# A change to a kernel

A Trainium2 kernel in raw Bass. Each change is traced through the code before it is run; then its result is given, and at the end why.

## The inputs

From the reference program:

~~~python
D_MODEL = 1024
BATCH = 1
SEQ = 1024
DEPTH = 2
DEC_BATCH = 8
DEC_SEQ = 1
PAST_LEN = 1024
PAGE_SIZE = 128
S5_WIDTH = D_MODEL // 2
S5_GROUP = 16
S5_GROUPS = S5_WIDTH // S5_GROUP
S5_STATE = 64
MLSTM_WIDTH = D_MODEL - S5_WIDTH
MLSTM_HEAD_DIM = 128
MLSTM_HEADS = MLSTM_WIDTH // MLSTM_HEAD_DIM
MLSTM_CHUNK = 64
ATT_HEAD_DIM = 128
ATT_HEADS = D_MODEL // ATT_HEAD_DIM
ATT_KV_HEADS = 2
ATT_GROUP = ATT_HEADS // ATT_KV_HEADS
ATT_WIDTH = ATT_HEADS * ATT_HEAD_DIM
IDX_HEADS = 8
IDX_DIM = 64
TOPK_MAX = 256
Q_BLOCK = 128
D_FF = 4 * D_MODEL
EPS = 1e-6
IN0_SIZES = (S5_WIDTH, MLSTM_WIDTH, MLSTM_WIDTH, MLSTM_WIDTH, MLSTM_WIDTH, MLSTM_HEADS, MLSTM_HEADS)
IN1_SIZES = (ATT_WIDTH, ATT_KV_HEADS * ATT_HEAD_DIM, ATT_KV_HEADS * ATT_HEAD_DIM, IDX_HEADS * IDX_DIM, IDX_DIM, IDX_HEADS)
IN0_WIDTH = sum(IN0_SIZES)
IN1_WIDTH = sum(IN1_SIZES)
kernel_name = "hybrid_s5_mlstm_dsa_decoder_step"
~~~

The reference program's inputs, by name, type and shape:

~~~text
x_prompt: float32 [1, 1024, 1024]
x_sample: float32 [8, 1, 1024]
state_s5_re: float32 [8, 32, 64]
state_s5_im: float32 [8, 32, 64]
state_mlstm_c: float32 [8, 4, 128, 128]
state_mlstm_n: float32 [8, 4, 128]
state_mlstm_m: float32 [8, 4]
cache_k: float32 [80, 128, 2, 128]
cache_v: float32 [80, 128, 2, 128]
cache_kidx: float32 [80, 128, 64]
page_table: int32 [8, 8]
norm_mix: float32 [2, 1024]
norm_mlp: float32 [2, 1024]
norm_final: float32 [1024]
w_in0: float32 [1024, 2568]
s5_lam_re: float32 [32, 64]
s5_lam_im: float32 [32, 64]
s5_log_dt: float32 [32]
s5_b_re: float32 [32, 64, 16]
s5_b_im: float32 [32, 64, 16]
s5_c_re: float32 [32, 16, 64]
s5_c_im: float32 [32, 16, 64]
s5_d: float32 [512]
w_glu: float32 [512, 512]
b_glu: float32 [512]
b_igate: float32 [4]
b_fgate: float32 [4]
w_out0: float32 [1024, 1024]
w_in1: float32 [1024, 2120]
w_out1: float32 [1024, 1024]
w_up: float32 [2, 1024, 4096]
w_down: float32 [2, 4096, 1024]
~~~

## The kernel

This version passes the check below. Parts that the changes do not touch are left out, as marked.

~~~python
import math
from contextlib import ExitStack
import concourse.bass as bass
import concourse.mybir as mybir
F32 = mybir.dt.float32
F32R = mybir.dt.float32r
I32 = mybir.dt.int32
ALU = mybir.AluOpType
ACT = mybir.ActivationFunctionType
AX_X = mybir.AxisListType.X
P = 128
D = 1024
KT = D // P
T = 1024
B = 8
N = T + B
CHUNKS = 3
CH = N // CHUNKS
# ... lines 19 to 25 left out
SC = 8
NC = T // SC
# ... lines 28 to 32 left out
DH = 128
# ... lines 34 to 48 left out
        self.sem = ctx.enter_context(nc.semaphore(name))
        self.base = 0
    def at(self, n):
        return n + self.base
    def passed(self, n):
        self.base += n
class Tiles:
    pass
class Machine:
    def __init__(self, ctx, nc, ins, outs):
# ... lines 59 to 65 left out
        self.inv_rms = sb("inv_rms", [P, N])
# ... lines 67 to 82 left out
        def signal(name):
            return Signal(ctx, nc, name)
        self.w_loaded0 = signal("w_loaded0")
        self.w_loaded1 = signal("w_loaded1")
        self.unit_done = signal("unit_done")
        self.set_free = signal("set_free")
# ... lines 89 to 101 left out
        self.x_back = signal("x_back")
        self.evac_a = signal("evac_a")
        self.evac_b = signal("evac_b")
        self.pe_a = signal("pe_a")
        self.pe_b = signal("pe_b")
        self.pe_c = signal("pe_c")
        self.pe_d = signal("pe_d")
        self.pe_e = signal("pe_e")
        self.act_a = signal("act_a")
        self.act_b = signal("act_b")
        self.act_c = signal("act_c")
        self.act_d = signal("act_d")
        self.act_e = signal("act_e")
        self.turned = signal("turned")
        self.applied = signal("applied")
        self.outer_done = signal("outer_done")
        self.key_alone = signal("key_alone")
        self.smp_keys = signal("smp_keys")
        self.smp_turned = signal("smp_turned")
        self.smp_rows = signal("smp_rows")
        self.smp_sum = signal("smp_sum")
        self.norms_in = signal("norms_in")
        self.state_out = signal("state_out")
        self.stage_in = [signal(f"stage_in{i}") for i in range(4)]
        self.dve_a = signal("dve_a")
        self.dve_b = signal("dve_b")
# ... lines 128 to 133 stand in the diff
        self.dma_a = signal("dma_a")
        self.dma_b = signal("dma_b")
        self.dma_c = signal("dma_c")
        self.dma_d = signal("dma_d")
        self.dma_e = signal("dma_e")
        self.dma_f = signal("dma_f")
        self.dma_g = signal("dma_g")
        self.dma_h = signal("dma_h")
        self.ring_out = [signal("ring_out0"), signal("ring_out1")]
        self.side_done = signal("side_done")
        self.side_free = [signal("side_free0"), signal("side_free1")]
        self.e_set = signal("e_set")
        self.u_clear = signal("u_clear")
        self.u_in = signal("u_in")
        self.k_out = signal("k_out")
        self.mt_in = signal("mt_in")
        self.scanned = signal("scanned")
        self.turned_back = signal("turned_back")
        self.s0_placed = signal("s0_placed")
        self.o_gated = signal("o_gated")
        self.y_out = signal("y_out")
        self.fin_set = signal("fin_set")
        self.page_in = [signal(f"page_in{b}") for b in range(B)]
    def tile(self, stack, name, shape, side="left"):
        return stack.enter_context(self.nc.sbuf_tensor(f"{name}{self.layer}", shape, F32, side=side))
def place_wide(m, name="proj", rows=20):
    m.proj = m.tile(m.right, name, [P, rows, N], side="right")
# ... lines 161 to 208 left out
def token_cols(n):
    return slice(n * CH, (n + 1) * CH)
def phase_load_x(m):
    nc = m.nc
    place_wide(m, "x_rows")
    x_tok = m.proj[:, 0:KT, 0:T]
    x_smp = m.proj[0:B, 8, 0:D]
    sq = m.proj[:, 9, 0:D]
    ssq = m.row_stat[:, 0]
    w_in = m.ins["w_in0"].rearrange("(k p) n -> p k n", p=P)
    with nc.Block() as block:
# ... lines 220 to 270 left out
        def _(dve):
            V = nc.vector
            V.memset(m.inv_rms[:, 0:1], 0.0).then_inc(m.set_free.sem, 2)
            V.memset(m.inv_rms[:, 1:2], 0.0).then_inc(m.unit_done.sem, 2)
            V.memset(m.inv_rms[:, 2:3], 0.0).then_inc(m.w_split.sem, 2)
# ... lines 276 to 285 left out
    m.unit_done.passed(2)
# ... lines 287 to 303 left out
def split_unit(pool, m, slot, j):
    w_loaded = m.w_loaded1 if slot else m.w_loaded0
    pool.wait_ge(w_loaded.sem, w_loaded.at(16 * j + 16))
    pool.wait_ge(m.unit_done.sem, m.unit_done.at(2 * j + slot - 1))
# ... lines 308 to 315 left out
        last = m.nc.gpsimd.tensor_tensor(parts(lo[:, k]), x[:, k], hi[:, k], ALU.subtract)
    return last
def product_parts(nc, out, w_hi, w_lo, x_hi, x_lo, first, last):
    for n, (w, x) in enumerate(((w_hi, x_hi), (w_hi, x_lo), (w_lo, x_hi))):
        for c in range(CHUNKS):
            ins = nc.tensor.matmul(out[c], parts(w), parts(x[:, token_cols(c)]), start=first and n == 0,
                                   stop=last and n == 2)
    return ins
def unit_matmuls(pe, m, slot, j, x_hi, x_lo, ready=None):
    banks = [m.ps[3 * slot + c][:, 0:CH] for c in range(CHUNKS)]
    pe.wait_ge(m.w_split.sem, m.w_split.at(2 * j + slot + 1))
    pe.wait_ge(m.set_free.sem, m.set_free.at(2 * j + slot + 1))
    for k in range(KT):
        if ready:
            ready(k)
        last = product_parts(m.nc, banks, m.w_hi[:, slot, k, :], m.w_lo[:, slot, k, :], x_hi[:, k], x_lo[:, k],
                             k == 0, k == KT - 1)
    last.then_inc(m.unit_done.sem, 1)
def units_passed(m, n):
    m.w_loaded0.passed(16 * (n // 2))
    m.w_loaded1.passed(16 * (n // 2))
    for s in (m.unit_done, m.set_free, m.w_split):
# ... lines 338 to 340 left out
def low_tile(dve, m, x_hi, x_lo, gain, k, before=0):
# ... lines 342 to 344 left out
def square_tile(act, m, k, before=0):
    if k >= 3:
        act.wait_ge(m.sq_used.sem, m.sq_used.at(before * (KT - 1) + k - 2))
    m.nc.scalar.activation(m.sq[k % 2] if k else m.inv_rms[:], m.resid[:, k, :], ACT.Square).then_inc(m.sq_done.sem, 1)
def add_square(dve, m, k, before=0):
    dve.wait_ge(m.sq_done.sem, m.sq_done.at(before * KT + k + 1))
    if k:
        dve.drain()
        m.nc.vector.tensor_tensor(m.inv_rms[:], m.inv_rms[:], m.sq[k % 2], ALU.add).then_inc(m.sq_used.sem, 1)
# ... lines 354 to 358 left out
def last_tile_act(act, m, gain):
# ... lines 360 to 362 left out
    m.nc.scalar.activation(m.inv_rms[:], m.inv_rms[:], ACT.Sqrt).then_inc(m.inv_done.sem, 1)
def last_tile_dve(dve, m, gain):
    low_tile(dve, m, m.x_hi, m.x_lo, gain, KT - 1)
    add_square(dve, m, KT - 1)
    for c in range(CHUNKS):
        dve.wait_ge(m.ssq_done.sem, m.ssq_done.at(c + 1))
        ins = m.nc.vector.tensor_scalar(m.inv_rms[:, token_cols(c)], m.ps[6 + c % 2][:, 0:CH], 1.0 / D, EPS, ALU.mult, ALU.add)
# ... lines 370 to 372 left out
    m.nc.vector.reciprocal(m.inv_rms[:], m.inv_rms[:]).then_inc(m.mean_set.sem, 1)
    dve.wait_ge(m.inv_done.sem, m.inv_done.at(1))
def first_units(pe, m):
    nc = m.nc
    tile_ready = norm_ready(pe, m)
    def ready(k):
        if k == KT - 2:
            pe.wait_ge(m.sq_used.sem, m.sq_used.at(KT - 1))
            for c in range(CHUNKS):
                if c == 2:
                    pe.wait_ge(m.mean_part.sem, m.mean_part.at(1))
                nc.tensor.matmul(m.ps[6 + c % 2][:, 0:CH], m.ones[:], m.inv_rms[:, token_cols(c)], start=True, stop=True
# ... lines 385 to 395 left out
def tile_final(eng, m, u):
    eng.wait_ge(m.set_free.sem, m.set_free.at(u + 3))
# ... lines 398 to 400 left out
        self.at = 0
# ... lines 402 to 418 left out
    at = a.at
# ... lines 420 to 456 left out
def side_schedule():
    at = {}
# ... lines 459 to 466 left out
    for b, slot in enumerate(((11, 6), (12, 1), (12, 6), (13, 3), (15, 5), (16, 0), (16, 4), (17, 1))):
        put(*slot, "swap_in", b)
    for b, slot in enumerate(((12, 3), (13, 0), (13, 5), (14, 0), (16, 2), (16, 7), (17, 4), (17, 7))):
        put(*slot, "swap_out", b)
    for i, slot in enumerate(((14, 4), (14, 6), (15, 0), (15, 1), (15, 2), (17, 2), (17, 5), (17, 6), (18, 1), (18, 4),
# ... lines 472 to 479 left out
    return at, order, {task: n for n, task in enumerate(order)}
def phase_in0(m):
# ... lines 482 to 499 left out
    def bank(*task):
# ... lines 501 to 513 left out
    with nc.Block() as block:
# ... lines 515 to 540 left out
        def _(sp):
            def load(u):
                load_unit(sp, m, u % 2, u // 2, w_in[:, :, u * P:u * P + P])
            def store(u):
                if u < 16:
                    sp.wait_ge(m.set_free.sem, m.set_free.at(u + 3))
                else:
                    sp.wait_ge(m.o_gated.sem, m.o_gated.at(u - 15))
                dst = m.s5_dram[u * P:(u + 1) * P] if u < 4 else m.ml_dram[:, u - 4]
                sp.dma_start(dst, m.ring[u % 2][:]).then_inc(m.ring_out[u % 2].sem, 16)
# ... lines 551 to 554 left out
            for part, name in enumerate(("re", "im")):
# ... lines 556 to 558 left out
            for at, name in enumerate(("re", "im", "re")):
                sp.dma_start(s.s0_rows[:, :, GS * at:GS * at + GS],
                             m.ins["state_s5_" + name].rearrange("(a b) g s -> (b g) a s", a=2)).then_inc(m.dma_c.sem, 16)
            for part, name in enumerate(("re", "im")):
# ... lines 563 to 567 left out
            with nc.allow_non_contiguous_dma("16 bytes a row"):
# ... lines 569 to 578 left out
            for slot in range(2):
                sp.wait_ge(m.ring_out[slot].sem, m.ring_out[slot].at(16 * units // 2))
        @block.tensor
        def _(pe):
# ... lines 583 to 588 left out
            def lam():
                begin("lam", 0)
                pe.wait_ge(m.dma_a.sem, m.dma_a.at(80))
                for part in range(2):
                    last = nc.tensor.transpose(bank("lam", 0)[:, G * part:G * part + G], s.lam_rows[:, part, :],
                                               m.ident[0:G, 0:G])
                last.then_inc(m.side_done.sem, 1)
            def s0():
                begin("s0", 0)
                pe.wait_ge(m.dma_c.sem, m.dma_c.at(48))
                for turned in range(2):
                    for a in range(2):
                        last = nc.tensor.transpose(bank("s0", 0)[:, P * (2 * turned + a):P * (2 * turned + a) + P],
                                                   s.s0_rows[:, a, GS * turned:GS * turned + P], m.ident[:])
                last.then_inc(m.side_done.sem, 1)
            def c(part):
                begin("c", part)
                pe.wait_ge(m.dma_b.sem, m.dma_b.at(64))
                for t in range(4):
                    last = nc.tensor.transpose(bank("c", part)[:, P * t:P * t + P], s.c_rows[:, part, t, :], m.ident[:])
                last.then_inc(m.side_done.sem, 1)
            def et(i):
                begin("et", i)
                pe.wait_ge(m.e_set.sem, m.e_set.at(i + 1))
                for n in range(QUAD):
                    last = nc.tensor.transpose(bank("et", i)[:, P * n:P * n + P], s.e[:, QUAD * i + n], m.ident[:])
                last.then_inc(m.side_done.sem, 1)
            def k(half):
                begin("k", half)
                pe.wait_ge(m.e_set.sem, m.e_set.at(G // QUAD))
                for n in range(G // 2):
                    g = half * (G // 2) + n
                    last = nc.tensor.matmul(bank("k", half)[:, GC * n:GC * n + GC], s.e[:, g], s.ct0[:, g], start=True, stop=True)
                last.then_inc(m.side_done.sem, 1)
            def m1(i):
# ... lines 624 to 627 left out
                for n, g in enumerate(range(*tri[i])):
                    last = nc.tensor.matmul(bank("m1", i)[:, UW * n:UW * n + UW], s.et[:, g], s.u[:, g], start=True, stop=True)
                last.then_inc(m.side_done.sem, 1)
            def swap_in(b):
                begin("swap_in", b)
                both_freed(pe, "m1", (QUAD * b + QUAD - 1) // 3)
                nc.tensor.matmul(bank("swap_in", b).rearrange("p (g n) -> p g n", g=QUAD), s.swap, s.bp[:, quad(b), 1:1 + NC],
                                 start=True, stop=True).then_inc(m.side_done.sem, 1)
            def swap_out(b):
                begin("swap_out", b)
                pe.wait_ge(m.scanned.sem, m.scanned.at(b + 1))
                nc.tensor.matmul(bank("swap_out", b).rearrange("p (g n) -> p g n", g=QUAD), s.swap, s.bp[:, quad(b), 1:1 + NC],
                                 start=True, stop=True).then_inc(m.side_done.sem, 1)
            def y(i):
# ... lines 642 to 646 left out
                for n, g in enumerate(range(*tri[i])):
                    out = bank("y", i)[:, YW * n:YW * n + YW]
# ... lines 649 to 651 left out
            def final(_):
                begin("fin", 0)
                pe.wait_ge(m.turned_back.sem, m.turned_back.at(G // QUAD))
                out = bank("fin", 0)
# ... lines 656 to 673 left out
            for u in range(2, units):
                def beside(step, u=u):
                    for kind, i in side_at.get((u, step), ()):
# ... lines 677 to 679 left out
            pe.wait_ge(m.set_free.sem, m.set_free.at(units + 1))
            for step in range(KT):
                last = product_parts(nc, [m.ps[chunk][0:36, 0:CH] for chunk in range(CHUNKS)], m.last_hi[:, step],
                                     m.last_lo[:, step], m.x_hi[:, step], m.x_lo[:, step], step == 0, step == KT - 1)
            last.then_inc(m.pe_a.sem, 1)
        @block.scalar
        def _(act):
# ... lines 687 to 698 left out
            def load_u():
                act.wait_ge(m.ring_out[0].sem, m.ring_out[0].at(32))
                act.wait_ge(m.ring_out[1].sem, m.ring_out[1].at(32))
                act.wait_ge(m.u_clear.sem, m.u_clear.at(1))
                for step in range(SC):
                    rows = slice(P - GC * step - GC, P - GC * step)
                    act.dma_start(s.u[rows, :, 0:NC], by_channel[:, :, NC * step:NC * step + NC]).then_inc(m.u_in.sem, 16)
                act.dma_start(s.u[P - GC:P, :, NC + 1:YW], by_channel[:, :, T:N]).then_inc(m.u_in.sem, 16)
                act.dma_start(s.u[0:GC, :, YW:UW], by_channel[:, :, T:N]).then_inc(m.u_in.sem, 16)
            def et(i):
                done(act, "et", i)
                nc.scalar.copy(s.et[:, quad(i)].rearrange("p g n -> p (g n)"), bank("et", i)).then_inc(free("et", i), 1)
            def k(half):
                done(act, "k", half)
                nc.scalar.copy(s.kall[:, half * (G // 2):(half + 1) * (G // 2)].rearrange("p g c -> p (g c)"),
                               bank("k", half)[:, 0:G // 2 * GC]).then_inc(free("k", half), 1)
# ... lines 715 to 721 left out
            def m1(i):
                done(act, "m1", i)
                g0, g1 = tri[i]
                nc.scalar.copy(s.bp[:, g0:g1, 1:BW], bank("m1", i)[:, 0:UW * (g1 - g0)].rearrange("p (g n) -> p g n", n=UW)
# ... lines 726 to 730 left out
            def y(i):
                done(act, "y", i)
                g0, g1 = tri[i]
                nc.scalar.copy(s.u[:, g0:g1, 0:YW], bank("y", i)[:, 0:YW * (g1 - g0)].rearrange("p (g n) -> p g n", n=YW)
                               ).then_inc(free("y", i), 1)
                for half in range(2):
                    g = slice(half * (G // 2), (half + 1) * (G // 2))
                    if g0 < g.stop <= g1:
                        both_freed(act, "y", i)
                        for step in range(SC):
                            act.dma_start(y_channel[:, g, NC * step:NC * step + NC], s.u[GC * step:GC * step + GC, g, 0:NC]
                                          ).then_inc(m.y_out.sem, 16)
                        act.dma_start(y_channel[:, g, T:N], s.u[0:GC, g, NC + 1:YW]).then_inc(m.y_out.sem, 16)
            def final(_):
                done(act, "fin", 0)
                out = bank("fin", 0)
                nc.scalar.copy(fin[0:G, 0:P], out[0:G, 0:P])
                nc.scalar.copy(fin[:, P:3 * P], out[:, P:3 * P]).then_inc(m.fin_set.sem, 1)
                act.wait_ge(m.fin_set.sem, m.fin_set.at(1))
                for part, name in enumerate(("re", "im")):
# ... lines 751 to 755 left out
            def gate(u):
                act.wait_ge(m.set_free.sem, m.set_free.at(u + 3))
# ... lines 758 to 760 left out
            for u in range(2, units):
                for step in range(KT):
                    for kind, i in side_at.get((u, step), ()):
# ... lines 764 to 770 left out
        def _(dve):
# ... lines 772 to 782 left out
            V.tensor_copy(m.inv_rms[:, 0:512], m.ps[6][:])
            V.tensor_copy(m.inv_rms[:, 512:T], m.ps[7][:]).then_inc(m.evac_a.sem, 1)
            dve.wait_ge(m.mean_part.sem, m.mean_part.at(2))
            V.tensor_copy(m.inv_rms[:, T:N], m.ps[6][:, 0:B]).then_inc(m.evac_a.sem, 1)
            V.drain()
            def evac(u):
                dve.wait_ge(m.unit_done.sem, m.unit_done.at(u + 1))
                if u >= 2:
                    dve.wait_ge(m.ring_out[u % 2].sem, m.ring_out[u % 2].at(16 * (u // 2)))
                out = m.ring[u % 2]
                for c in range(CHUNKS):
                    src, r, dst = m.ps[3 * (u % 2) + c][:, 0:CH], m.inv_rms[:, token_cols(c)], out[:, token_cols(c)]
                    if u < 4:
                        w = CH // SC if c < 2 else NC - 2 * (CH // SC)
                        c0 = c * (CH // SC)
                        if c == 2:
                            V.tensor_tensor(out[:, T:N], src[:, SC * w:CH], r[:, SC * w:CH], ALU.mult)
                        dst = out[:, 0:T].rearrange("p (s c) -> p c s", s=SC)[:, c0:c0 + w, :]
                        src, r = (t[:, 0:SC * w].rearrange("p (c s) -> p c s", s=SC) for t in (src, r))
                    last = V.tensor_tensor(dst, src, r, ALU.mult)
                last.then_inc(m.set_free.sem, 1)
# ... lines 804 to 815 left out
            def angles():
                done(dve, "lam", 0)
                V.tensor_copy(s.lam, bank("lam", 0)[:, 0:2 * G].rearrange("p (a g) -> p a g", a=2)).then_inc(free("lam", 0), 1)
# ... lines 819 to 897 left out
            def samples():
                done(dve, "s0", 0)
                rows = bank("s0", 0).rearrange("p (t b g) -> p t b g", t=2, b=B)
# ... lines 901 to 942 left out
            def c_first():
                done(dve, "c", 0)
                done(dve, "c", 1)
                rows = [bank("c", part).rearrange("p (g c) -> p g c", g=G) for part in range(2)]
# ... lines 947 to 952 left out
            def c_quad(i):
                rows = [bank("c", part).rearrange("p (g c) -> p g c", g=G)[:, quad(i)] for part in range(2)]
# ... lines 955 to 992 left out
            def rotate(b):
# ... lines 994 to 996 left out
                V.tensor_tensor(t, bank("swap_in", b).rearrange("p (g n) -> p g n", g=QUAD), table_quad(1, b), ALU.mult
# ... lines 998 to 1004 left out
                for g in range(QUAD * b, QUAD * b + QUAD):
                    row = s.bp[:, g, 1:1 + NC]
                    last = V.tensor_tensor_scan(row, s.size[:, g:g + 1].to_broadcast([P, NC]), row, 0.0, ALU.mult, ALU.add)
                last.then_inc(m.scanned.sem, 1)
            def rotate_back(b):
# ... lines 1010 to 1012 left out
                V.tensor_tensor(t, bank("swap_out", b).rearrange("p (g n) -> p g n", g=QUAD), table_quad(1, b), ALU.mult
# ... lines 1014 to 1076 left out
            for c in range(CHUNKS):
                for rows in (slice(0, 4), slice(32, 36)):
                    V.tensor_tensor(m.gates[rows, 0, token_cols(c)], m.ps[c][rows, 0:CH], m.inv_rms[rows, token_cols(c)], ALU.mult)
# ... lines 1080 to 1097 left out
    for slot, q in enumerate(m.side_free):
        q.passed(len([n for n in range(len(side_order) - 1) if n % 2 == slot]))
    for q in m.ring_out:
# ... lines 1101 to 1149 left out
def phase_ml_front(m):
# ... lines 1151 to 1162 left out
    with nc.Block() as block:
        @block.sync
        def _(sp):
# ... lines 1166 to 1172 left out
            with nc.allow_non_contiguous_dma("32 bytes a row"):
# ... lines 1174 to 1189 left out
        def _(act):
# ... lines 1191 to 1197 left out
            def tanh(k):
                act.wait_ge(m.dve_b.sem, m.dve_b.at(k + 1))
                nc.scalar.activation(inner[:, k], inner[:, k], ACT.Tanh, scale=cubic * math.sqrt(2 / math.pi)
# ... lines 1201 to 1204 left out
            nc.scalar.activation(s.tmp, s.tmp, ACT.Exp, scale=-1.0).then_inc(m.act_c.sem, 1)
# ... lines 1206 to 1213 left out
            def gate(o):
                act.wait_ge(m.pe_a.sem, m.pe_a.at(o + 1))
                for c in range(CHUNKS):
                    last = nc.scalar.activation(gated[:, o, token_cols(c)], m.ps[3 * (o % 2) + c][:, 0:CH], ACT.Sigmoid,
                                                bias=m.b_glu[:, o:o + 1], scale=0.5)
# ... lines 1219 to 1222 left out
            nc.scalar.copy(s.pack[0:4], s.ig[:, 0:T])
            nc.scalar.activation(s.pack[64:68], s.mask[:, 0:T], ACT.Exp)
            nc.scalar.activation(s.pack[96:100], s.mx[:, 0:T], ACT.Exp, scale=-1.0)
# ... lines 1226 to 1305 left out
        def _(pe):
            def rows(o, k):
                for c in range(CHUNKS):
                    last = nc.tensor.matmul(m.ps[3 * (o % 2) + c][:, 0:CH], w_glu[:, k, o * P:(o + 1) * P],
                                            y[:, k, token_cols(c)], start=(k == 0), stop=(k == 3))
# ... lines 1311 to 1343 left out
def phase_ml_chunks(m):
    nc = m.nc
    s = m.ml
    scale = DH ** -0.5
    ps_a, ps_s, ps_v, ps_k = m.ps[0], m.ps[1], m.ps[2], m.ps[3]
    W = DH + 1
    heads = lambda bank: bank[:].rearrange("p (h t) -> p h t", h=MH)
# ... lines 1351 to 1359 left out
    with nc.Block() as block:
# ... lines 1361 to 1482 left out
        def _(act):
            for c in range(NMC):
# ... lines 1485 to 1495 left out
                nc.scalar.copy(s.v_ext[c % 2][:, :, 0:DH], heads(ps_v)).then_inc(m.act_b.sem, 1)
# ... lines 1497 to 1499 left out
                if c == 0:
                    act.wait_ge(m.smp_turned.sem, m.smp_turned.at(2))
                    nc.scalar.copy(s.n_rows[0:B * MH, 1], v_bank[0:B * MH, 0:P]).then_inc(m.act_e.sem, 1)
            act.wait_ge(m.mean_part.sem, m.mean_part.at(1))
            nc.scalar.copy(s.n_rows[0:MH, 0], ps_a[0:MH, 0:P]).then_inc(m.act_e.sem, 1)
# ... lines 1505 to 1528 left out
        def _(dve):
            V = nc.vector
            def weigh(c):
                dve.wait_ge(m.pe_b.sem, m.pe_b.at(c + 1))
                dve.wait_ge(m.pool_a.sem, m.pool_a.at(c + 1))
                V.scalar_tensor_tensor(s.probs[c % 2], heads(ps_s), scale, s.probs[c % 2], ALU.mult, ALU.mult
# ... lines 1535 to 1592 left out
            V.scalar_tensor_tensor(s.kw, k, scale, s.bc_s[:, 1], ALU.mult, ALU.mult).then_inc(m.smp_keys.sem, 1)
# ... lines 1594 to 1629 left out
def phase_out(m, w_name, layer):
# ... lines 1631 to 1636 left out
    with nc.Block() as block:
# ... lines 1638 to 1657 left out
        def _(act):
            for k in range(KT):
                nc.scalar.copy(parts(x_hi[:, k]), m.normed[:, k]).then_inc(m.tiles_ready.sem, 1)
# ... lines 1661 to 1684 left out
def add_unit(dve, m, slot, u, tile):
    nc = m.nc
    dve.wait_ge(m.unit_done.sem, m.unit_done.at(u + 1))
    for c in range(CHUNKS):
        x = m.resid[:, bass.ds(tile, 1), token_cols(c)].rearrange("p a n -> p (a n)")
        last = nc.vector.tensor_tensor(x, m.ps[3 * slot + c][:, 0:CH], x, ALU.add)
    last.then_inc(m.set_free.sem, 1)
def phase_mlp(m, layer):
# ... lines 1693 to 1701 left out
    with nc.Block() as block:
# ... lines 1703 to 1753 left out
        def _(act):
            last_tile_act(act, m, m.g_mlp[layer])
            with act.Fori(0, FF_GROUPS * KT // 2) as i:
                for slot in range(2):
# ... lines 1758 to 1762 left out
                    nc.scalar.copy(parts(x), m.relu[slot]).then_inc(m.act_a.sem, 1)
# ... lines 1764 to 1771 left out
        def _(dve):
# ... lines 1773 to 1778 left out
            def rectify(g, j, slot, first=False):
                u = j * 2 + slot
                dve.wait_ge(m.unit_done.sem, m.unit_done.at(g * per_group + u + 1))
                if not first:
                    dve.wait_ge(m.dve_b.sem, m.dve_b.at(g * KT + u - 1))
                for c in range(CHUNKS):
                    last = nc.vector.scalar_tensor_tensor(m.relu[slot][:, token_cols(c)], m.ps[3 * slot + c][:, 0:CH], 0.0,
                                                          m.inv_rms[:, token_cols(c)], ALU.max, ALU.mult)
                last.then_inc(m.dve_a.sem, 1)
                dve.wait_ge(m.dve_a.sem, m.dve_a.at(g * KT + u + 1))
                nc.vector.memset(m.mark[:], 0.0).then_inc(m.set_free.sem, 1)
# ... lines 1790 to 1819 left out
def phase_final(m):
# ... lines 1821 to 1824 left out
    m.sq = [m.inv_rms[:], m.tile(m.left, "y_sq", [P, N])[:]]
# ... lines 1826 to 1832 left out
    with nc.Block() as block:
# ... lines 1834 to 1844 left out
        def _(pe):
# ... lines 1846 to 1858 left out
            for t in range(n_out):
                last = nc.tensor.matmul(m.ps[6][0:rows(t), t:t + 1], m.inv_rms[:, t * P:t * P + rows(t)], m.ones[:, 0:1],
# ... lines 1861 to 1899 left out
Q_UNITS, KV_UNITS, QI_UNITS = 8, 4, 4
def score_width(i):
    return P * (i + 1)
def l1_tiles(m):
# ... lines 1904 to 1908 left out
    at = 2 * N + KT * (IDIM + IH)
# ... lines 1910 to 1922 left out
    s.q_s = x.take(B, AH)
# ... lines 1924 to 1927 left out
    s.after = x.take(TB)
# ... lines 1929 to 1936 left out
    s.before = x.take(B, PAGES, parts=SB)
# ... lines 1938 to 1954 left out
def phase_in1(m):
# ... lines 1956 to 1962 left out
    with nc.Block() as block:
# ... lines 1964 to 1981 left out
        def _(pe):
# ... lines 1983 to 1986 left out
            pe.wait_ge(m.set_free.sem, m.set_free.at(units + 1))
            for k in range(KT):
                last = product_parts(nc, [m.ps[c][0:M, 0:CH] for c in range(CHUNKS)], m.last_hi[:, k], m.last_lo[:, k],
# ... lines 1990 to 2001 left out
        def _(dve):
            last_tile_dve(dve, m, m.g_mix[1])
            for u in range(units):
                dve.wait_ge(m.unit_done.sem, m.unit_done.at(u + 1))
                for c in range(CHUNKS):
                    last = nc.vector.tensor_tensor(m.proj[:, QIT + u, token_cols(c)], m.ps[3 * (u % 2) + c][:, 0:CH],
                                                   m.inv_rms[:, token_cols(c)], ALU.mult)
                last.then_inc(m.set_free.sem, 1)
            dve.wait_ge(m.pe_a.sem, m.pe_a.at(1))
            for c in range(CHUNKS):
                nc.vector.tensor_tensor(m.proj[0:M, KI, token_cols(c)], m.ps[c][0:M, 0:CH],
                                        m.inv_rms[0:M, token_cols(c)], ALU.mult)
# ... lines 2014 to 2020 left out
def phase_rows(m):
# ... lines 2022 to 2024 left out
    x = m.proj
# ... lines 2026 to 2082 left out
def phase_index(m):
    nc = m.nc
    s = m.l1
    x = m.proj
# ... lines 2087 to 2093 left out
    with nc.Block() as block:
# ... lines 2095 to 2149 left out
        def _(act):
            for n, (i, h) in enumerate(steps):
# ... lines 2152 to 2160 left out
        def _(dve):
# ... lines 2162 to 2197 left out
            for n, (i, h) in enumerate(steps):
# ... lines 2199 to 2232 left out
def phase_topk(m):
# ... lines 2234 to 2258 left out
    s.q_rows = q_rows
    w_in = m.ins["w_in1"].rearrange("(k p) n -> p k n", p=P)
    w_out = m.ins["w_out1"].rearrange("(k p) n -> p k n", p=P)
    units = Q_UNITS + KV_UNITS
    limits = news[:, 256:256 + TB]
    base = news[:, 272:272 + TB].bitcast(I32)
    next_bit = news[:, 288:320].bitcast(I32)
    n_blocks = TB + 1
    n_pages = m.ins["cache_k"].shape[0]
    BITS = 31
    def unit_steps(step):
        if step < 0:
            return range(0, 6)
        if step < first_turn - 1:
            return range(3 * step + 6, min(3 * step + 9, KT * Q_UNITS))
        return range(KT * Q_UNITS + 2 * (step - first_turn + 1), KT * Q_UNITS + 2 * (step - first_turn + 2))
    def unit_banks(u):
        at = 3 * (u % 2) if u < Q_UNITS else 0
        return [m.ps[at + c][:, 0:CH] for c in range(CHUNKS)]
    ended = {}
    for step in range(-1, BITS):
        for n in unit_steps(step):
            if n % KT == KT - 1:
                ended[step + 1] = n // KT
    with nc.Block() as block:
        @block.sync
        def _(sp):
# ... lines 2286 to 2292 stand in the diff
                    page = sp.value_load(s.table[0:1, b * PAGES + j:b * PAGES + j + 1], min_val=0, max_val=n_pages - 1)
                    if j == 0 and b >= 2:
                        sp.wait_ge(m.pe_b.sem, m.pe_b.at(KVH * (b - 1)))
                    sp.dma_start(k_pages[b % 2][:, j], m.ins["cache_k"][bass.ds(page, 1)].rearrange("a p h d -> p (a h d)")
                                 ).then_inc(m.page_in[b].sem, 16)
            load(2)
            load(3)
            load_keys(0)
            load_keys(1)
            for u in range(Q_UNITS):
                store(u)
                load(u + 4)
            for b in range(2, B):
                load_keys(b)
            for slot in range(2):
                load_unit(sp, m, slot, units // 2, w_out[:, :, slot * P:slot * P + P])
            for slot in range(2):
                sp.wait_ge(m.ring_out[slot].sem, m.ring_out[slot].at(16 * Q_UNITS // 2))
            sp.wait_ge(m.unit_done.sem, m.unit_done.at(units))
            for back, cols in ((m.dma_a, slice(0, T // 2)), (m.dma_b, slice(T // 2, T))):
                sp.dma_start(q_rows[:, :, cols], m.q_dram[:, :, cols]).then_inc(back.sem, 16)
            sp.wait_ge(m.act_c.sem, m.act_c.at(n_blocks))
            for name, rows, new in (("k", k_rows, smp[:, 0:KVH * DH]), ("v", s.v_tok, smp[:, KVH * DH:])):
                sp.dma_start(m.outs["p_" + name].rearrange("b (t p) h d -> p (b t) (h d)", p=P), rows).then_inc(m.stored.sem, 16)
# ... lines 2317 to 2324 stand in the diff
                u, k = n // KT, n % KT
                if k == 0:
                    pe.wait_ge(m.w_split.sem, m.w_split.at(u + 1))
                    pe.wait_ge(m.set_free.sem, m.set_free.at(u + 1 if u <= Q_UNITS else u + 2))
                last = product_parts(nc, unit_banks(u), m.w_hi[:, u % 2, k, :], m.w_lo[:, u % 2, k, :], x_hi[:, k], x_lo[:, k],
                                     k == 0, k == KT - 1)
                if k == KT - 1:
                    last.then_inc(m.unit_done.sem, 1)
            def turn_keys(t):
                b, g = tasks[t]
                if t == 0:
                    pe.wait_ge(m.set_free.sem, m.set_free.at(Q_UNITS + 2))
                if g == 0:
                    pe.wait_ge(m.page_in[b].sem, m.page_in[b].at(16 * PAGES))
                if t == two_from + 1:
                    pe.wait_ge(m.set_free.sem, m.set_free.at(units + 2))
                if t >= 1:
                    pe.wait_ge(m.act_b.sem, m.act_b.at(t if t <= two_from else t - 1))
                for j in range(PAGES):
                    last = nc.tensor.transpose(turned_of(t)[j // 4][:, (j % 4) * PAGE:(j % 4 + 1) * PAGE],
                                               k_pages[b % 2][:, j, g * DH:(g + 1) * DH], m.ident[:])
                last.then_inc(m.pe_b.sem, 1)
# ... lines 2347 to 2352 stand in the diff
                                            start=True, stop=True)
                last.then_inc(m.pe_c.sem, 1)
            def rows(t):
                n = P if t < TB else B
                cols = slice(t * P, t * P + n)
                if t == 0:
                    pe.wait_ge(m.set_free.sem, m.set_free.at(units + 2))
                    pe.wait_ge(m.act_b.sem, m.act_b.at(2 * B))
                if t >= 2:
                    pe.wait_ge(m.act_c.sem, m.act_c.at(t - 1))
                for i, tile in enumerate((KT1, KT1 + 1, VT1, VT1 + 1)):
                    last = nc.tensor.transpose(m.ps[2 * (t % 2) + i // 2][0:n, (i % 2) * P:(i % 2 + 1) * P], m.proj[:, tile, cols],
                                               m.ident[:])
                last.then_inc(m.pe_d.sem, 1)
            group = s.same.rearrange("p b j -> p (b j)")
            for step in range(-1, BITS):
                pe.wait_ge(m.dve_b.sem, m.dve_b.at(step + 2))
                nc.tensor.matmul(counts[0:SB, 0:1], group, s.cnt[0:SB, 0:1], start=True, stop=True).then_inc(m.pe_a.sem, 1)
                t = step - first_turn
                if t >= 1:
                    key_logits(t - 1)
                if t >= 0:
                    turn_keys(t)
                for n in unit_steps(step):
                    unit_step(n)
            t = BITS - first_turn
            n = unit_steps(BITS - 1).stop
# ... lines 2380 to 2387 left out
            pe.wait_ge(m.dve_b.sem, m.dve_b.at(BITS + 2))
            nc.tensor.matmul(counts[0:SB, 0:1], group, s.cnt[0:SB, 0:1], start=True, stop=True)
            nc.tensor.matmul(counts[0:SB, 1:2], s.before.rearrange("p b j -> p (b j)"), s.cnt[0:SB, 1:2],
                             start=True, stop=True).then_inc(m.pe_a.sem, 1)
            for k in range(2, KT):
                unit_step(KT * (units - 1) + k)
            pe.wait_ge(m.dve_e.sem, m.dve_e.at(1))
            nc.tensor.transpose(news[:, SB:2 * SB], s.page_score[:, 0:PAGE], m.ident[0:SB, 0:SB])
            nc.tensor.matmul(news[:, 2 * SB:2 * SB + B], m.ones[0:SB, :], s.last_val, start=True, stop=True)
            t += 1
            next_keys()
            while t < 2 * B - 1:
                t += 1
                turn_keys(t)
                key_logits(t - 1)
            key_logits(2 * B - 1)
            pe.wait_ge(m.dve_d.sem, m.dve_d.at(1))
            nc.tensor.matmul(news[:, 0:SB], m.ones[:], s.new_logit.rearrange("p b h -> p (b h)"), start=True, stop=True
                             ).then_inc(m.pe_e.sem, 1)
            for t in range(n_blocks):
                rows(t)
        @block.scalar
        def _(act):
            def copy_keys(t):
                act.wait_ge(m.pe_b.sem, m.pe_b.at(t + 1))
                if t >= 2:
                    act.wait_ge(m.pe_c.sem, m.pe_c.at(t - 1))
# ... lines 2415 to 2420 stand in the diff
                    if n in by_act:
# ... lines 2422 to 2427 stand in the diff
                copy_keys(t)
            for t in range(n_blocks):
                n = P if t < TB else B
                act.wait_ge(m.pe_d.sem, m.pe_d.at(t + 1))
                for i, dst in enumerate((k_rows[:, t], s.v_tok[:, t]) if t < TB else (smp[:, 0:KVH * DH], smp[:, KVH * DH:])):
                    last = nc.scalar.copy(dst, m.ps[2 * (t % 2) + i][0:n, 0:KVH * DH])
                last.then_inc(m.act_c.sem, 1)
        @block.vector
        def _(dve):
            V = nc.vector
            V.memset(s.cnt, 0.0)
            V.memset(s.cand, 0.0)
            V.memset(s.need, 0.0)
            V.memset(s.keep, 0)
            for k in range(BITS - 1):
                V.memset(next_bit[:, k:k + 1], (3 << k) >> 1)
            V.memset(s.limit, 0.0)
            V.drain()
            V.memset(s.cnt[:, 1:2], 1e9)
            width = lambda i, x: x.shape[1] if i else PAGES * x.shape[1]
            for i, x, n in sets:
                V.memset(s.limit[:, i:i + 1], width(i, x) - TOPK + 0.5)
# ... lines 2450 to 2461 stand in the diff
            def count(i, mark, x, n):
                V.tensor_scalar(mark[0:n], x, s.cand[0:n, i:i + 1], 0.0, ALU.is_lt, ALU.add, accum_out=s.cnt[0:n, i:i + 1])
                if i == 0:
                    V.drain().then_inc(m.dve_b.sem, 1)
            for mark, (i, x, n) in zip(marks, sets):
                count(i, mark, x, n)
            V.drain()
            dve.wait_ge(m.pe_a.sem, m.pe_a.at(1))
            V.tensor_copy(s.cnt[0:SB, 0:1], counts[0:SB, 0:1])
            V.drain()
            V.tensor_tensor(s.need, s.cnt, s.limit, ALU.is_gt)
            V.tensor_scalar(s.after, s.limit, -1.0, TOPK - 0.5, ALU.mult, ALU.add)
            V.drain()
            V.tensor_scalar(s.sign, s.need, -2.0, 1.0, ALU.mult, ALU.add)
            V.tensor_tensor(s.after, s.after, s.need, ALU.mult)
            V.drain()
            V.tensor_tensor(s.limit, s.limit, s.after, ALU.add)
            for i, x, n in sets:
                V.tensor_scalar(x, x, s.sign[0:n, i:i + 1], None, ALU.mult)
            V.drain()
            V.tensor_copy(s.after, s.limit)
            V.memset(s.cand.bitcast(I32), 1 << (BITS - 1))
            V.memset(base, 1 << (BITS - 2))
            V.drain()
            for i, x, n in sets:
                if i in by_act:
                    V.tensor_scalar(s.after[:, i:i + 1], s.limit[:, i:i + 1], 2.0, -0.5 - width(i, x), ALU.mult, ALU.add)
            V.drain()
            V.tensor_copy(limits, s.after)
            V.drain().then_inc(m.dve_a.sem, 1)
            for step in range(BITS):
                k = BITS - 1 - step
                for mark, (i, x, n) in zip(marks, sets):
                    if i not in by_act:
# ... lines 2496 to 2502 stand in the diff
                V.tensor_tensor(s.keep[:, 1:TB], s.cnt[:, 1:TB], limits[:, 1:TB], ALU.is_le)
                dve.wait_ge(m.pe_a.sem, m.pe_a.at(step + 2))
                V.tensor_tensor(s.keep[0:SB, 0:1], counts[0:SB, 0:1], s.after[0:SB, 0:1], ALU.is_le)
                V.drain()
                ins = V.scalar_tensor_tensor(s.cand.bitcast(I32), s.keep, k, base, ALU.logical_shift_left, ALU.bitwise_or)
                if step < BITS - 1:
                    ins.then_inc(m.dve_a.sem, 1)
                V.drain()
            V.scalar_tensor_tensor(s.after, s.cand, 0.75 * 2.0 ** -23, s.cand, ALU.mult, ALU.add)
            V.memset(s.cnt, 0.0)
            V.drain()
            for mark, (i, x, n) in zip(marks, sets):
                if i in by_act:
                    V.tensor_scalar(mark, x, s.after[:, i:i + 1], 0.0, ALU.is_lt, ALU.add, accum_out=s.cnt[:, i:i + 1])
            V.tensor_copy(s.tau, s.cand)
            V.drain()
            V.tensor_tensor(s.need, s.cnt, s.limit, ALU.is_le)
            V.tensor_tensor(s.after, s.after, s.cand, ALU.subtract)
            V.drain()
            V.tensor_tensor(s.after, s.after, s.need, ALU.mult)
            for i, x, n in sets:
                V.tensor_scalar(x, x, s.sign[0:n, i:i + 1], None, ALU.mult)
            V.drain()
            for i in by_act:
                V.tensor_tensor(s.tau[:, i:i + 1], s.cand[:, i:i + 1], s.after[:, i:i + 1], ALU.add)
            V.drain()
            V.tensor_tensor(s.tau, s.tau, s.sign, ALU.mult)
            for u in range(max(ended.values()) + 1, units - 1):
                evict(u)
            V.drain()
            for i, x, n in sets:
                w = x.shape[1]
# ... lines 2535 to 2540 stand in the diff
                    ins.then_inc(m.dve_d.sem, 1)
                tau, cnt, need = s.tau[0:n, i:i + 1], s.cnt[0:n, i:i + 1], s.need[0:n, i:i + 1]
                V.tensor_scalar(junk[0:n, 0:w], x, tau, 0.0, ALU.is_gt, ALU.add, accum_out=cnt)
                if i:
                    V.tensor_scalar(equal[0:n, 0:w], x, tau, None, ALU.is_equal)
                    V.drain()
                    V.tensor_scalar(need, cnt, -1.0, float(TOPK), ALU.mult, ALU.add)
                else:
                    V.tensor_scalar(equal[0:n, 0:w], x, tau, 0.0, ALU.is_equal, ALU.add, accum_out=s.cnt[0:n, 1:2])
                    V.drain().then_inc(m.dve_b.sem, 1)
                    dve.wait_ge(m.pe_a.sem, m.pe_a.at(BITS + 2))
                    V.tensor_scalar(need, counts[0:SB, 0:1], -1.0, float(TOPK), ALU.mult, ALU.add)
                    V.drain()
                    V.tensor_tensor(need, need, counts[0:SB, 1:2], ALU.subtract)
                V.tensor_tensor_scan(rank[0:n, 0:w], equal[0:n, 0:w], equal[0:n, 0:w], 0.0, ALU.add, ALU.max)
                V.drain()
                V.scalar_tensor_tensor(rank[0:n, 0:w], rank[0:n, 0:w], need, equal[0:n, 0:w], ALU.is_le, ALU.mult)
                V.drain()
                V.tensor_tensor(rank[0:n, 0:w], rank[0:n, 0:w], junk[0:n, 0:w], ALU.add)
                V.drain()
                V.tensor_scalar(x, rank[0:n, 0:w], -NEG, NEG, ALU.mult, ALU.add)
                V.drain()
                if i == 0:
                    V.tensor_scalar(s.last_val, s.last_row, x[:, PAGE:PAGE + 1], None, ALU.mult).then_inc(m.dve_e.sem, 1)
            dve.wait_ge(m.pe_e.sem, m.pe_e.at(1))
            V.tensor_copy(s.mask_t.rearrange("p b j -> p (b j)"), news[:, SB:2 * SB])
            V.tensor_copy(s.mask_new, news[:, 2 * SB:2 * SB + B])
            V.tensor_copy(s.new_logit.rearrange("p b h -> p (b h)"), news[:, 0:SB])
            dve.wait_ge(m.pe_c.sem, m.pe_c.at(2 * B))
            V.drain()
            V.tensor_tensor(s.s_logit, s_bank[:].rearrange("p (j b h) -> p j b h", j=PAGES, b=B),
                            s.mask_t.rearrange("p b j -> p j b").unsqueeze(3).to_broadcast([P, PAGES, B, AH]), ALU.add)
            V.tensor_tensor(s.new_logit, s.new_logit, s.mask_new.unsqueeze(2).to_broadcast([P, B, AH]), ALU.add)
    for q in (m.dve_a, m.act_a):
        q.passed(BITS)
    for q in (m.dve_b, m.pe_a):
        q.passed(BITS + 2)
    for q in (m.pe_b, m.pe_c, m.act_b):
        q.passed(2 * B)
    for q in (m.dve_d, m.dve_e, m.pe_e):
        q.passed(1)
    for q in (m.pe_d, m.act_c):
        q.passed(n_blocks)
    for q in m.page_in:
# ... lines 2585 to 2590 stand in the diff
    s = m.l1
    scale = DH ** -0.5
    r = Carver(m.resid[:])
    masked = [r.take(T) for _ in range(2)]
    probs_t = [r.take(TB, P) for _ in range(2)]
    o_tok = [r.take(DH) for _ in range(2)]
    ps_s = [m.ps_pair[0], m.ps_pair[1]]
    by_dve, by_act = m.ps[4], m.ps[5]
    ps_o, ps_ot = m.ps[6], m.ps[7]
    st = s.stat
    x = m.proj
    heads = [(i, h) for i in range(TB) for h in range(AH)]
    n_heads = len(heads)
    quarters = lambda rows: [m.proj[:, row, p * KVH * DH:(p + 1) * KVH * DH] for row in rows for p in range(PAGES // 2)]
    spare = r.take(PAGES, KVH * DH)
    old_keys = Carver(m.keys[:, :, TB * KVH * DH:]).take(PAGES, KVH * DH)
    v_pages = [quarters((0, 1)), quarters((VT1, VT1 + 1)), [spare[:, j] for j in range(PAGES)],
               [old_keys[:, j] for j in range(PAGES)]]
    BH = B * AH
    flat3 = lambda t: t.rearrange("p b h -> p (b h)")
    flat4 = s.s_logit.rearrange("p j b h -> p (j b h)")
    by_j = s.s_logit.rearrange("p j b h -> p j (b h)")
    last_page = m.ins["cache_v"].shape[0] - 1
    top_row, top_all, sum_all, o_smp = ps_o[0:BH, DH:DH + P], ps_o[:, 256:256 + BH], ps_o[:, 320:320 + BH], ps_o[:, 384:384 + BH]
    top_at, spread_at, exp_at, add_at, sum_at, out_at = 0, 2, 5, 7, 8, 60
    smp_at = {12 + 3 * t: (t // KVH, t % KVH) for t in range(B * KVH)}
    def dve_blocks(i):
        return (i + 1) // 2
    with nc.Block() as block:
# ... lines 2620 to 2710 left out
        def _(dve):
            V = nc.vector
            def mask(n):
# ... lines 2714 to 2722 left out
                V.tensor_scalar(st[:, a + 1:a + 2], st[:, a:a + 1], -scale, None, ALU.mult).then_inc(m.dve_a.sem, 1)
# ... lines 2724 to 2786 left out
        def _(act):
            def exps(n):
# ... lines 2789 to 2792 left out
                nc.scalar.activation(masked[n % 2][:, 0:w], masked[n % 2][:, 0:w], ACT.Exp, bias=st[:, a + 1:a + 2],
                                     scale=scale, accum_out=st[:, a + 2:a + 3]).then_inc(m.act_a.sem, 1)
            def copy_t(n):
# ... lines 2796 to 2800 left out
                nc.scalar.copy(probs_t[n % 2][:, half:i + 1].rearrange("p a n -> p (a n)"), by_act[:, 0:(i + 1 - half) * P]
                               ).then_inc(m.act_b.sem, 1)
            def out(n):
                i, h = heads[n]
                act.wait_ge(m.pe_d.sem, m.pe_d.at(n + 1))
                nc.scalar.copy(m.normed[:, h, i * P:(i + 1) * P], ps_ot[:, 0:P]).then_inc(m.act_c.sem, 1)
            exps(0)
            exps(1)
            for n in range(n_heads + 2):
# ... lines 2810 to 2815 left out
                if n == exp_at:
                    act.wait_ge(m.dve_d.sem, m.dve_d.at(3))
                    nc.scalar.activation(flat4, flat4, ACT.Exp, scale=scale)
                    nc.scalar.activation(flat3(s.new_p), flat3(s.new_p), ACT.Exp, scale=scale).then_inc(m.act_d.sem, 1)
# ... lines 2820 to 2833 left out
def program(nc, ins, outs):
    with ExitStack() as ctx:
        m = Machine(ctx, nc, ins, outs)
        m.spill = nc.dram_tensor("resid_spill", [P, KT, N], F32).ap()
        m.s5_dram = nc.dram_tensor("s5_by_channel", [S5_W, N], F32).ap()
        m.y_dram = nc.dram_tensor("s5_outputs", [S5_W, N], F32).ap()
        m.ml_dram = nc.dram_tensor("ml_inputs", [P, 16, N], F32).ap()
# ... lines 2841 to 2871 left out
~~~

## The check

Each version is built for the chip and then run in the instruction-level simulator with its race detector on. The run must end, and the outputs must be finite and agree with the reference within bounds. A version can fail by a data race, a semaphore race, a deadlock, NaN or inf, wrong values, a read of memory that it has not written, or a refusal by the build. The simulator fills memory that was never written with NaN and refuses most reads of bytes that still belong to an earlier tile.

## Change 1, to the kernel above

~~~diff
--- before.py
+++ after.py
@@ -128,6 +128,7 @@
         self.dve_c = signal("dve_c")
         self.dve_d = signal("dve_d")
         self.dve_e = signal("dve_e")
+        self.q_scaled = signal("q_scaled")
         self.pool_a = signal("pool_a")
         self.pool_b = signal("pool_b")
         self.pool_c = signal("pool_c")
@@ -2286,7 +2287,7 @@
             def load(u):
                 load_unit(sp, m, u % 2, u // 2, w_in[:, :, u * P:u * P + P])
             def store(u):
-                sp.wait_ge(m.set_free.sem, m.set_free.at(u + 3))
+                sp.wait_ge(m.q_scaled.sem, m.q_scaled.at(u + 1))
                 sp.dma_start(m.q_dram[:, u], m.proj[:, u % 2]).then_inc(m.ring_out[u % 2].sem, 16)
             def load_keys(b):
                 for j in range(PAGES):
@@ -2317,8 +2318,16 @@
                 sp.dma_start(m.outs["s_" + name].rearrange("b a h d -> (b a) (h d)"), new).then_inc(m.stored.sem, 16)
         @block.gpsimd
         def _(pool):
+            def scale(u):
+                pool.wait_ge(m.set_free.sem, m.set_free.at(u + 3))
+                row = m.proj[:, u % 2]
+                nc.gpsimd.tensor_tensor(row, row, m.inv_rms[:], ALU.mult)
+                nc.gpsimd.drain()
+                nc.gpsimd.tensor_copy(s.q_s[:, :, u], row[:, T:N]).then_inc(m.q_scaled.sem, 1)
             for u in range(2, units):
                 split_unit(pool, m, u % 2, u // 2)
+                if u - 2 < Q_UNITS:
+                    scale(u - 2)
         @block.tensor
         def _(pe):
             def unit_step(n):
@@ -2347,6 +2356,8 @@
             def key_logits(t):
                 b, g = tasks[t]
                 pe.wait_ge(m.act_b.sem, m.act_b.at(t + 1))
+                if t == 0:
+                    pe.wait_ge(m.q_scaled.sem, m.q_scaled.at(Q_UNITS))
                 for j in range(PAGES):
                     at = (j * B + b) * AH + g * AG
                     last = nc.tensor.matmul(s_bank[:, at:at + AG], keys_t[t % 2][:, j], s.q_s[:, b, g * AG:(g + 1) * AG],
@@ -2415,6 +2426,13 @@
                 for half in range(2):
                     last = nc.scalar.copy(keys_t[t % 2][:, 4 * half:4 * half + 4].rearrange("p j k -> p (j k)"), turned_of(t)[half][:])
                 last.then_inc(m.act_b.sem, 1)
+            def copy_unit(u):
+                act.wait_ge(m.unit_done.sem, m.unit_done.at(u + 1))
+                if u >= 2:
+                    act.wait_ge(m.ring_out[u % 2].sem, m.ring_out[u % 2].at(16 * (u // 2)))
+                for c, bank in enumerate(unit_banks(u)):
+                    last = nc.scalar.copy(m.proj[:, u % 2, token_cols(c)], bank)
+                last.then_inc(m.set_free.sem, 1)
             for step in range(BITS):
                 act.wait_ge(m.dve_a.sem, m.dve_a.at(step + 1))
                 for mark, (n, x, rows) in zip(marks, sets):
@@ -2422,6 +2440,8 @@
                         last = nc.scalar.activation(mark, x, ACT.Sign, bias=s.cand[:, n:n + 1], scale=-1.0,
                                                     accum_out=s.cnt[:, n:n + 1])
                 last.then_inc(m.act_a.sem, 1)
+                if ended.get(step, Q_UNITS) < Q_UNITS:
+                    copy_unit(ended[step])
                 if step >= first_turn:
                     copy_keys(step - first_turn)
             for t in range(BITS - first_turn, 2 * B):
@@ -2450,12 +2470,9 @@
             V.drain()
             def evict(u):
                 dve.wait_ge(m.unit_done.sem, m.unit_done.at(u + 1))
+                dve.wait_ge(m.set_free.sem, m.set_free.at(u + 2))
                 banks = unit_banks(u)
-                if u < Q_UNITS:
-                    V.tensor_tensor(s.q_s[:, :, u], banks[2][:, CH - B:CH], m.inv_rms[:, T:N], ALU.mult)
-                    if u >= 2:
-                        dve.wait_ge(m.ring_out[u % 2].sem, m.ring_out[u % 2].at(16 * (u // 2)))
-                dst = m.proj[:, u % 2 if u < Q_UNITS else u - Q_UNITS + 2]
+                dst = m.proj[:, u - Q_UNITS + 2]
                 for c in range(CHUNKS):
                     last = V.tensor_tensor(dst[:, token_cols(c)], banks[c], m.inv_rms[:, token_cols(c)], ALU.mult)
                 last.then_inc(m.set_free.sem, 1)
@@ -2496,7 +2513,7 @@
                         count(i, mark, x, n)
                 if step >= 1:
                     V.tensor_tensor(base, s.cand.bitcast(I32), next_bit[:, k:k + 1].to_broadcast([P, TB]), ALU.bitwise_xor)
-                if step in ended:
+                if ended.get(step, 0) >= Q_UNITS:
                     evict(ended[step])
                 V.drain()
                 dve.wait_ge(m.act_a.sem, m.act_a.at(step + 1))
@@ -2535,6 +2552,7 @@
                 if i == 4:
                     evict(units - 1)
                     V.drain()
+                    dve.wait_ge(m.q_scaled.sem, m.q_scaled.at(Q_UNITS))
                     for g in range(KVH):
                         ins = V.tensor_tensor(s.new_logit[:, :, g * AG:(g + 1) * AG], s.q_s[:, :, g * AG:(g + 1) * AG],
                                               m.proj[:, KT1 + g, T:N].unsqueeze(2).to_broadcast([P, B, AG]), ALU.mult)
@@ -2585,6 +2603,7 @@
         q.passed(16 * PAGES)
     for q in m.ring_out:
         q.passed(16 * Q_UNITS // 2)
+    m.q_scaled.passed(Q_UNITS)
     units_passed(m, units)
 def phase_attend(m):
     nc = m.nc
~~~

### Trace

1. Hunks in diff order.
 - A new semaphore `q_scaled`.
 - `store(u)` on SP waits `q_scaled` at u+1 instead of `set_free` at u+3. It reads `m.proj[:, u % 2]`.
 - Pool gets `scale(u)`: wait `set_free` u+3, multiply row u%2 by `m.inv_rms` in place, drain, copy eight columns to `s.q_s[:, :, u]`, increment `q_scaled`. It runs after `split_unit` of unit u+2.
 - PE: `key_logits(0)` waits `q_scaled` at 8.
 - ACT: `copy_unit(u)` copies three banks to row u%2 and increments `set_free`; called at step s when `ended[s]` is below 8.
 - DVE: `evict` serves units 8 to 11 only and waits `set_free` at u+2.
 - DVE: evicts in the step loop only when `ended` is at least 8.
 - DVE: waits `q_scaled` at 8 before `new_logit`.
 - `m.q_scaled.passed(Q_UNITS)`.

2. The `set_free` numbering. `V.memset(m.inv_rms[:, 0:1], 0.0).then_inc(m.set_free.sem, 2)` gives two credits. The printed line after the first block passes two only for `unit_done`, and `tile_final` waits u+3 for unit u. So relative value u+3 means unit u is evacuated, and u+2 means unit u-1 is.

3. Which units end when. `unit_steps(-1)` is 0..5, step 0 is 6..8, step 1 is 9..11. Unit 0 ends with n=7 in PE step 0, so `ended[1]=0`. Unit 3 ends with n=31 in step 8 (30..32), so `ended[9]=3`. Unit 7 ends with n=63 in step 19, so `ended[20]=7`. At three k-steps a trip no two units of eight share a key. The value of `first_turn` is in left-out lines; for all 64 k-steps to be issued it must be at least 21. With 21, units 8 and 9 end with n=71 and 79 in steps 23 and 27, giving `ended[24]=8` and `ended[28]=9`. ACT's `ended.get(step, Q_UNITS) < Q_UNITS` picks 0..7 and DVE's `ended.get(step, 0) >= Q_UNITS` picks 8 and 9. The tail `range(max(ended.values()) + 1, units - 1)` picks unit 10 and `evict(units - 1)` picks 11. Each unit is evacuated once: 8 + 4 = 12 increments, as `units_passed(m, units)` expects.

4. Can the two incrementers of `set_free` meet one wait? ACT raises it to 10 with unit 7. DVE's `evict(8)` waits `set_free.at(10)` before its work, so its increment to 11 follows all eight of ACT's. `evict(9)` waits 11, which is DVE's own completed increment. Each value has one producer order; the question closes on `dve.wait_ge(m.set_free.sem, m.set_free.at(u + 2))`.

5. Do the PSUM banks stay apart? Unit u<8 uses banks 0-2 or 3-5. PE's unit u waits `set_free.at(u + 1)`, so unit u-2 has been copied by ACT. Unit 2 waits 3, meaning unit 0 copied. Unit 8 uses banks 0-2 and waits 9, unit 6 copied. Unit 9 waits 11, unit 8 evicted from the same banks. `turn_keys(0)` waits 10, unit 7 copied, before reusing banks of the upper set. `evict(8)` reads banks 0-2 after `unit_done` 9, while ACT is long past unit 6. The Trainium skill makes any two engines on one bank and quadrant a collision; ACT reads only banks of a finished unit, which PE does not rewrite until the increment on ACT's third copy. The first two copies complete before it because ScalarE's queue is strict FIFO.

6. Row reuse in `m.proj`. For u=2, `copy_unit` waits `ring_out[0]` at 16, the completed store of unit 0. That store waited `q_scaled` at 1, which came on the Pool copy of unit 0. So ACT's overwrite follows the Pool multiply, the Pool read and the DMA read. For u=7 it waits `ring_out[1]` at 48, three stores (1, 3, 5). One store per slot is in flight, since the next needs the copy that waits for it. Units 0 and 1 need no wait; their first write comes after `dve_a` 2 or more, so no earlier than DVE's initial work, and later than the previous block.

7. Does Pool read its own fresh result? The in-place `tensor_tensor` covers all 128 partitions, `nc.gpsimd.drain()` follows, then `tensor_copy`. The skill warns that consecutive Pool instructions do not order different cores; here each partition belongs to the same core in both instructions, and the drain waits for the engine to go idle. The store is issued only after the copy's increment, which lies beyond the drain. Operands are SBUF only, so Pool's lack of PSUM access is respected: PSUM is read by ACT instead. Shapes match: row and `inv_rms` are [128, 1032]; `s.q_s[:, :, u]` and `row[:, T:N]` are [128, 8]. Three column ranges of 344 fill all 1032 before the multiply.

8. Is `inv_rms` final and unchanged? DVE's old `evict` read it for every unit, and `evict(units - 1)` still reads it after the last `scale`. It was written in the earlier phase, so Pool only reads beside DVE's reads. The product is the same number as before, copied in fp32 and then multiplied.

9. Deadlock: the Pool queue. `scale(0)` sits after split 2 and before split 3. Split 3 is needed by PE at n=24, in step 6. `scale(0)` needs `copy_unit(0)` in ACT step 1, which needs `dve_a` 2, which needs DVE step 0 and thereby `pe_a` 2 from PE step 0. PE is far beyond that. In the middle: PE starts unit 5 at n=40 in step 11; split 5 waits for `scale(2)`, for copy 2, with unit 2 ending at n=23 in step 5 and ACT step 6. Closed with a margin of several steps.

10. Deadlock: PE on `set_free`. Unit 4 starts at n=32 in step 8 and waits copy 2 at ACT step 6, which waits store 0. Store 0 needs `scale(0)`, already free. PE blocked in `unit_step` has already issued that step's `pe_a`, so DVE and ACT can reach the copy.

11. Deadlock: SP. The order is load 2, load 3, keys 0 and 1, then store u and load u+4. Store u needs split u+2. Store 0 needs load 2, store 1 load 3, store 2 load 4 (issued after store 0), store 7 load 9 (after store 5). All are earlier on the queue. The body of `load_unit` is left out; splitting u+2 precedes `scale(u)`, so a wait there for the slot's previous split would be met. Key loads with a `pe_b` wait come after all stores, and pages 0 and 1 before, so `turn_keys(0)` is fed.

12. Deadlock: the end of the queries. PE's `key_logits(0)`, at step 22 if `first_turn` is 21, waits `q_scaled` 8. `scale(7)` needs split 9 (unit 7 done in PE step 19, load 9 as above) and copy 7 in ACT step 20, which needs only DVE step 19. Copy 7 precedes any `copy_keys` on ACT. No arc returns to step 22. DVE's `evict(8)` comes in step 24, long after copy 7.

13. Readers of `s.q_s`. PE reads it first in `key_logits(0)`, guarded by the new wait and in PE order for later t. DVE reads it in the i==4 branch, guarded by `dve.wait_ge(m.q_scaled.sem, m.q_scaled.at(Q_UNITS))`. Both wait for the full eight. Later phases lie beyond the block.

14. Removed DVE work leaves `V.drain()` after the branch and the mask arithmetic unchanged. `q_scaled` has one incrementer, Pool, and is rebased by 8. No tile is added, so no space question arises; one semaphore more is small.

15. Weighing: no fault was found. The riskiest new access is ACT's overwrite of row u%2 while Pool and the store still use it, closed by `act.wait_ge(m.ring_out[u % 2].sem, ...)` behind the `q_scaled` wait in `store`. Next is the handover of `set_free`, closed by the wait at u+2. What remains is left-out code such as `load_unit`. The forecast is a pass.

Verdict before the run: it passes the check (chance of passing: 88 in 100).

### Result

The version passed the check.

## Why change 1 passed

A near version failed with a data race:

~~~text
RaceCondition: Single-core race (core 0)
READ(small1) without proper synchronization with prior op WRITE(small1) which is Pool instruction #935, but this READ is only synchronized with Pool instructions through #933.
Prior Instruction I-10481 :  PL TensorCopy out=[dt.float32@small1_set+782:[[2140, 128], [8, 8]]] in=[dt.float32@proj1_set+1024:[[6192, 128], [1, 8]]]  update:S[q_scaled]++1
Current Instruction I-11248 :  PE Matmult wait:S[act_b]>=15 out=[dt.float32@ps2_set+516:[[1024, 128], [1, 4]]] in=[dt.float32@small1_set+780:[[2140, 128], [1, 4]], dt.float32@keys1_set+5120:[[6144, 128], [1, 128]]] start_tensor_calc=True stop_tensor_calc=True tile_size=(128, 128) tile_position=(0, 0) 
~~~

From that version to this one:

~~~diff
--- before.py
+++ after.py
@@ -2357,4 +2357,6 @@
                 b, g = tasks[t]
                 pe.wait_ge(m.act_b.sem, m.act_b.at(t + 1))
+                if t == 0:
+                    pe.wait_ge(m.q_scaled.sem, m.q_scaled.at(Q_UNITS))
                 for j in range(PAGES):
                     at = (j * B + b) * AH + g * AG
@@ -2551,4 +2553,5 @@
                     evict(units - 1)
                     V.drain()
+                    dve.wait_ge(m.q_scaled.sem, m.q_scaled.at(Q_UNITS))
                     for g in range(KVH):
                         ins = V.tensor_tensor(s.new_logit[:, :, g * AG:(g + 1) * AG], s.q_s[:, :, g * AG:(g + 1) * AG],
~~~

The change splits the making of `s.q_s`. Before, DVE wrote each column itself. Now Pool writes it with `nc.gpsimd.tensor_copy(s.q_s[:, :, u], row[:, T:N])`, and PE still reads it in `key_logits`. The easiest place to break is that read: PE's `act_b` wait is on ACT's key copies and does not cover Pool's last columns. In the passing version the line that holds it is `pe.wait_ge(m.q_scaled.sem, m.q_scaled.at(Q_UNITS))` at t == 0; later tasks follow in PE order.

The near version lacks it, and its message names the pair. Pool writes columns from 782 with step 8; PE reads four elements from 780 and writes at PSUM offset 516. With `s_bank` starting at 512, that is j=0, b=0, g=1, so t=1. `s.q_s` then starts at 776, and 782 is unit 6, one of the read heads 4 to 7.

PE was synchronized only through Pool #933, two short of #935. The likely bound is the `w_split` wait for unit 8: Pool runs split 8, then `scale(6)`, so that wait covers `scale(5)` but not `scale(6)`. Unit 9's wait would cover it, but PE first starts unit 9 after `key_logits(1)`. That two engines' accesses to the same bytes, one of them a write, must be ordered is the check's rule, and the message applies it.

On a chip. No chip run of this version is shown, and a pass in the simulator leaves that open.

The trace in hindsight. The forecast was right. Step 13 decided it: it names PE's read of `s.q_s` and the wait for all eight columns. Step 15 ranked another access riskiest, the overwrite of row u%2.

One step is false. Step 12 says copy 7 "needs only DVE step 19"; `copy_unit(7)` also waits `unit_done.at(8)` and `ring_out[1].at(48)`. Both are met, since PE finishes unit 7 in step 19 and stores 1, 3 and 5 depend on earlier copies, so the conclusion stands.

Step 3's keys 24 and 28 and step 12's step 22 assume `first_turn` is 21, which is left out. Step 5 relies on the unprinted `turned_of`, and step 11 on the unprinted `load_unit`; the pass settles these for the simulator only.

To carry over. When a write moves to another engine, check that each reader is ordered, directly by a wait or through another engine's wait, after that engine's write of the last column it reads. A wait on an earlier instruction of the new writer, such as a weight split, may cover only some columns.
